# A change to a kernel

A Trainium2 kernel in raw Bass. Each change is traced through the code before it is run; then its result is given, and at the end why.

## The inputs

From the reference program:

~~~python
D_MODEL = 1024
BATCH = 1
SEQ = 512
DEPTH = 1
DEC_BATCH = 8
DEC_SEQ = 4
PAST_LEN = 4096
PAGE_SIZE = 128
MIX_WIDTH = D_MODEL
POOL_WIDTH = MIX_WIDTH // 2
POOL_WINDOWS = (2, 4, 8, 16)
POOL_GROUPS = len(POOL_WINDOWS)
POOL_GROUP_DIM = POOL_WIDTH // POOL_GROUPS
POOL_BUF = max(POOL_WINDOWS) - 1
SGU_WIDTH = MIX_WIDTH - POOL_WIDTH
SGU_HEADS = 4
SGU_HEAD_DIM = SGU_WIDTH // SGU_HEADS
CHUNK = 128
IN_WIDTH = POOL_WIDTH + 2 * SGU_WIDTH
N_EXPERTS = 32
TOP_K = 4
D_FF = D_MODEL
SWIGLU_LIMIT = 7.0
SWIGLU_ALPHA = 1.702
MOE_BLOCK = 128
PLE_DIM = 256
RMS_EPS = 1e-6
LN_EPS = 1e-5
kernel_name = "hybrid_pool_sgu_moe_decoder_step"
_drawn_inputs = setup_inputs
def setup_inputs(seed: int = 0) -> dict:
    key = jax.random.key(seed)
    ks = jax.random.split(key, 32)
    f32 = jnp.float32
    nrm = lambda k, shape, scale: jax.random.normal(k, shape, f32) * scale
    return {
        "x_prompt": nrm(ks[0], (BATCH, SEQ, D_MODEL), 1.0),
        "x_sample": nrm(ks[1], (DEC_BATCH, DEC_SEQ, D_MODEL), 1.0),
        "state_pool": nrm(ks[2], (DEPTH, DEC_BATCH, POOL_BUF, POOL_WIDTH), 1.0),
        "p_prompt": nrm(ks[3], (DEPTH, BATCH, SEQ, PLE_DIM), 1.0),
        "p_sample": nrm(ks[4], (DEPTH, DEC_BATCH, DEC_SEQ, PLE_DIM), 1.0),
        "norm_mix": 1.0 + nrm(ks[5], (DEPTH, D_MODEL), 0.01),
        "w_in": nrm(ks[6], (DEPTH, D_MODEL, IN_WIDTH), D_MODEL ** -0.5),
        "w_pool": nrm(ks[7], (DEPTH, POOL_GROUPS, POOL_GROUP_DIM, POOL_GROUP_DIM), POOL_GROUP_DIM ** -0.5),
        "pool_scale": 1.0 + nrm(ks[8], (DEPTH, POOL_GROUPS, POOL_GROUP_DIM), 0.1),
        "sgu_ln_g": 1.0 + nrm(ks[9], (DEPTH, SGU_HEADS, SGU_HEAD_DIM), 0.01),
        "sgu_ln_b": nrm(ks[10], (DEPTH, SGU_HEADS, SGU_HEAD_DIM), 0.01),
        "sgu_w": nrm(ks[11], (DEPTH, SGU_HEADS, CHUNK, CHUNK), CHUNK ** -0.5),
        "sgu_b": 1.0 + nrm(ks[12], (DEPTH, SGU_HEADS, CHUNK), 0.1),
        "w_out": nrm(ks[13], (DEPTH, MIX_WIDTH, D_MODEL), MIX_WIDTH ** -0.5),
        "norm_ffn": 1.0 + nrm(ks[14], (DEPTH, D_MODEL), 0.01),
        "w_router": nrm(ks[15], (DEPTH, D_MODEL, N_EXPERTS), D_MODEL ** -0.5),
        "b_router": nrm(ks[16], (DEPTH, N_EXPERTS), 0.01),
        "w_up": nrm(ks[17], (DEPTH, N_EXPERTS, D_MODEL, 2 * D_FF), D_MODEL ** -0.5),
        "b_up": nrm(ks[18], (DEPTH, N_EXPERTS, 2 * D_FF), 0.01),
        "w_down": nrm(ks[19], (DEPTH, N_EXPERTS, D_FF, D_MODEL), D_FF ** -0.5),
        "b_down": nrm(ks[20], (DEPTH, N_EXPERTS, D_MODEL), 0.01),
        "w_ple_gate": nrm(ks[21], (DEPTH, D_MODEL, D_MODEL), D_MODEL ** -0.5),
        "w_ple_proj": nrm(ks[22], (DEPTH, PLE_DIM, D_MODEL), PLE_DIM ** -0.5),
        "norm_final": 1.0 + nrm(ks[23], (D_MODEL,), 0.01),
    }
def setup_inputs(seed=0):
    import zlib
    import numpy as np
    out = dict(_drawn_inputs(seed))
    spreads = {}
    factors = {'sgu_ln_g': 19.588,
     'sgu_ln_b': 65.024,
     'b_up': 8.0,
     'b_down': 59.875,
     'norm_final': 194.799,
     'norm_mix': 2.748,
     'norm_ffn': 10.959,
     'b_router': 8.0}
    for name, (base, spread) in spreads.items():
        noise = np.random.default_rng([zlib.crc32(name.encode()), seed]).standard_normal(out[name].shape)
        drawn = base * np.exp(spread * noise) if base else spread * noise
        out[name] = __import__('jax').numpy.asarray(drawn.astype(out[name].dtype))
    for name, factor in factors.items():
        out[name] = (out[name] * factor).astype(out[name].dtype)
    return out
~~~

## The kernel

This version passes the check below. Parts that the changes do not touch are left out, as marked.

~~~python
# ... lines 1 to 3 stand in the diff
F32 = mybir.dt.float32
F32R = mybir.dt.float32r
I32 = mybir.dt.int32
U32 = mybir.dt.uint32
ALU = mybir.AluOpType
ACT = mybir.ActivationFunctionType
AX = mybir.AxisListType
P = 128
RING = 6
SPLIT = 3
UP_CHUNKS = 8
# ... lines 15 to 18 left out
def build(nc, x_prompt, x_sample, state_pool, p_prompt, p_sample, norm_mix, w_in, w_pool, pool_scale,
# ... lines 20 to 22 left out
    SEQ, D = x_prompt.shape[1:]
    DB, DS = x_sample.shape[:2]
    NS = DB * DS
    T = SEQ + NS
    TT = SEQ // P + 1
    LAST = TT - 1
# ... lines 29 to 31 left out
    G = PW // P
# ... lines 33 to 37 left out
    E = w_router.shape[2]
    FF = w_down.shape[2]
# ... lines 40 to 42 left out
    OVER = T * TOPK // P - 1
    NBLK = E + OVER + 2
    LEAD = 16
    SB = LEAD + DS
# ... lines 47 to 52 stand in the diff
    dn_dram = w_down.rearrange("a e (c j p) n -> (a e c) p j n", p=P, j=2)
    ctx = ExitStack()
    with ctx:
        def sb(name, shape, dt=F32, scope=ctx):
            return scope.enter_context(nc.sbuf_tensor(name, shape, dt))
        def sem(name):
            return ctx.enter_context(nc.semaphore(name))
# ... lines 60 to 71 left out
        block_iota = sb("block_iota", [P, NBLK])
# ... lines 73 to 94 stand in the diff
        gates = sb("gates", [P, TT, 4, E])
        with ExitStack() as s:
# ... lines 97 to 135 left out
        with ExitStack() as s:
# ... lines 137 to 144 left out
            with ExitStack() as s2:
# ... lines 146 to 148 left out
                junk = sb("junk", [P, D], scope=s2)
            mix_lo = sb("mix_lo", [P, KD - 1, T], F32R, scope=s)
            xn2 = sb("xn2", [P, D], scope=s)
# ... lines 152 to 158 stand in the diff
                sumB = sb("sumB", [P, EXT], scope=s2)
                diff = sb("diff", [P, T], scope=s2)
                gated = sb("gated", [P, T], scope=s2)
# ... lines 162 to 207 left out
            before = sb("before", [P, P], scope=s)
# ... lines 209 to 216 left out
            expert_iota = sb("expert_iota", [P, E], scope=s)
# ... lines 218 to 220 left out
            two = sb("two", [P, 2, E], scope=s)
# ... lines 222 to 226 left out
        with ExitStack() as s:
            w_hi = sb("w_hi", [P, SPLIT, 2 * FF], F32R, scope=s)
            w_lo = sb("w_lo", [P, SPLIT, 2 * FF], F32R, scope=s)
            lin = sb("lin", [P, FF], scope=s)
# ... lines 231 to 235 left out
            glu = sb("glu", [P, FF], scope=s)
            route_tmp = sb("route_tmp", [P, TT, TOPK, E], scope=s)
# ... lines 238 to 245 stand in the diff
            sb("unused_rows", [P, 2, D], scope=s)
# ... lines 247 to 252 left out
            sb("bias_picks", [P, 2, P], scope=s)
# ... lines 254 to 260 left out
        HT = T // 2
# ... lines 262 to 266 left out
        ps = ctx.enter_context(nc.psum_tensor("ps", [P, 8, 512], F32))
# ... lines 268 to 283 left out
        def banks(name):
            n = 2 * (JOB[name] % 4)
            return ps[:, n:n + 2, :]
        h2_banks = ps[:, 4:6, :]
        logits_bank = ps[:, 6, :]
# ... lines 289 to 295 stand in the diff
        def w_out_part(k):
# ... lines 297 to 313 left out
        ld = {n: sem("ld_" + n) for n in (
# ... lines 315 to 317 left out
        s_const = sem("constants_made")
# ... lines 319 to 335 left out
        s_top = sem("tops")
# ... lines 337 to 344 stand in the diff
        s_hi = sem("chunk_hi")
# ... lines 346 to 366 left out
        s_pTp = sem("p_transposed")
# ... lines 368 to 375 stand in the diff
        s_picks = sem("picks_ready")
# ... lines 377 to 383 left out
        s_plep = sem("embedding_done")
        s_ple = sem("embedding_copied")
        s_code = sem("row_codes_ready")
        s_stage = sem("columns_staged")
        s_gather = sem("x_rows_landed")
# ... lines 389 to 395 stand in the diff
        s_act = sem("activation_ready")
# ... lines 397 to 399 left out
        s_y = sem("y_rows_ready")
        s_scat = sem("y_rows_stored")
        s_xzero = sem("x_rows_zeroed")
# ... lines 403 to 429 left out
        gu = ps[:, 0:4, :].rearrange("p a b -> p (a b)")
        dn = ps[:, 4:6, :].rearrange("p a b -> p (a b)")
        tp = ps[:, 6:8, :].rearrange("p a b -> p (a b)")
        def wait_lo(eng, J, s):
            eng.wait_ge(s_lo, STEP_CHUNKS * J + s + 1)
# ... lines 435 to 441 stand in the diff
        def wait_hi(eng, J, s):
            eng.wait_ge(s_hi, STEP_CHUNKS * J + s + 1)
        def wait_split_used(eng, used, J, s):
            if not (isinstance(J, int) and STEP_CHUNKS * J + s < SPLIT):
                eng.wait_ge(used, STEP_CHUNKS * J + s - SPLIT + 1)
# ... lines 447 to 454 left out
        def _(sp):
# ... lines 456 to 507 left out
            def load_dn(J, s, e, c):
                raw_free(J, s)
# ... lines 510 to 516 stand in the diff
                    load_dn(J, 2 * UP_CHUNKS + c, e_dn, c)
            sp.wait_ge(s_mix, 2 * G)
            sp.wait_ge(s_out, 16)
            for t in range(TT):
# ... lines 521 to 523 left out
                if t == LAST:
                    sp.wait_ge(s_outa, 1)
# ... lines 526 to 531 stand in the diff
                if c == FIRST_GATHER:
                    sp.wait_ge(s_gather, 16)
# ... lines 534 to 537 left out
            n_over = sp.value_load(over_i[0:1, 0:1], min_val=0, max_val=OVER)
            with sp.If(n_over > 0):
                with sp.Fori(0, OVER) as b:
                    with sp.If(b < n_over):
                        e_up = sp.value_load(block_expert_i[0:1, bass.ds(b + E, 1)], min_val=0, max_val=E - 1)
# ... lines 543 to 576 left out
        def _(pool):
            chain = [0]
            def link(ins):
                chain[0] += 1
                ins.then_inc(s_pchain, 1)
                pool.wait_ge(s_pchain, chain[0])
# ... lines 583 to 592 left out
            pool.affine_select(out=sgu_w_sb[:], in_=sgu_w_sb[:], compare_op=ALU.is_ge, fill=0.0, base=0,
                               pattern=[[0, G], [-1, P]], channel_multiplier=1).then_inc(s_wpart, 1)
            link(pool.memset(same_seq[:], 1.0))
            link(pool.affine_select(out=same_seq[:], in_=same_seq[:], compare_op=ALU.is_ge, fill=0.0, base=0,
                                    pattern=[[-DS, DB], [0, DS]], channel_multiplier=1))
            pool.affine_select(out=same_seq[:], in_=same_seq[:], compare_op=ALU.is_ge, fill=0.0, base=DS - 1,
                               pattern=[[DS, DB], [0, DS]], channel_multiplier=-1).then_inc(s_wpart, 1)
            pool.memset(ext[:, :, 0:LEAD], 0.0).then_inc(s_ext0, 1)
            pool.memset(ext[:, :, LEAD + SEQ:], 0.0).then_inc(s_ext0, 1)
            link(pool.iota(pos_iota[:], pattern=[[1, LEAD]], base=1, channel_multiplier=0,
                           allow_small_or_imprecise_dtypes=True))
# ... lines 604 to 607 left out
            pool.affine_select(out=before[:], in_=before[:], compare_op=ALU.is_gt, fill=0.0, base=0,
                               pattern=[[1, P]], channel_multiplier=-1).then_inc(s_const, 1)
            pool.iota(expert_iota[:], pattern=[[1, E]], base=0, channel_multiplier=0,
                      allow_small_or_imprecise_dtypes=True).then_inc(s_const, 1)
            pool.iota(slot_iota[:], pattern=[[1, P]], base=0, channel_multiplier=0,
                      allow_small_or_imprecise_dtypes=True).then_inc(s_const, 1)
            pool.iota(block_iota[:], pattern=[[1, NBLK]], base=0, channel_multiplier=0,
                      allow_small_or_imprecise_dtypes=True).then_inc(s_const, 1)
            link(pool.iota(row_code[:], pattern=[[TOPK * P, TT], [1, TOPK]], base=-NO_ROW, channel_multiplier=TOPK,
# ... lines 617 to 627 stand in the diff
# ... lines 628 to 630 left out
            for g in range(G):
# ... lines 632 to 637 left out
                for i in range(g + 1):
# ... lines 639 to 641 left out
                    ins = pool.tensor_tensor(dst[:, lo:EXT], src[:, lo:EXT], src[:, lo - sh:EXT - sh], ALU.add)
# ... lines 643 to 648 left out
# ... lines 649 to 658 stand in the diff
                pool.tensor_tensor(rstd2[:, t:t + 1], var2[:, t:t + 1], half_neg[:, 0:1], ALU.pow).then_inc(s_rstd, 1)
            last_token = pool.to_reg(T - 1)
            last_row = pool.to_reg(T * TOPK - 1)
            def gather(u, col):
                used = u if isinstance(u, int) else pool.to_reg(u)
                pool.wait_ge(s_xzero, 1)
                if not (isinstance(u, int) and u == 0):
                    pool.wait_ge(s_xtp, used)
                for t in range(TT):
                    pool.wait_ge(s_xrow[t], 16)
                pool.indirect_dma_start(x_rows[:], None, xn_dram[:, :], bass.IndirectOffsetOnAxis(ap=col, axis=0),
                                        bounds_check=last_token, oob_is_err=False).then_inc(s_gather, 16)
            def scatter(u):
                ready = u + 1 if isinstance(u, int) else pool.to_reg(u + 1)
                pool.wait_ge(s_y, 1)
                pool.wait_ge(s_stage, ready)
                pool.wait_ge(s_y, ready)
# ... lines 676 to 689 stand in the diff
            with pool.Fori(2, E - 1) as J:
                step(J)
            with pool.If(n_over > 0):
# ... lines 693 to 701 left out
        def _(act):
# ... lines 703 to 762 left out
            for g in range(G):
                name = ("u", g)
                if g == LASTG:
                    act.wait_ge(ld["w_out"], 16)
                    act.wait_ge(s_pout, 16 * POOL_STORES)
                    act.activation(w_out_hi0[:], w_out_a[:, 0], ACT.Copy).then_inc(s_woh, 1)
                    act.activation(w_out_hi1[:], w_out_a[:, 1], ACT.Copy).then_inc(s_woh, 1)
# ... lines 770 to 776 left out
# ... lines 777 to 786 stand in the diff
            def square2(t):
                act.wait_ge(s_outd, t + 1)
# ... lines 789 to 797 stand in the diff
                               accum_out=exp_sum[:, t:t + 1]).then_inc(s_exp, 1)
            bias_high()
            for t in range(TT):
                square2(t)
                if t < LAST:
# ... lines 803 to 805 left out
                    act.activation(h2T[:], h2_banks.rearrange("p a (b n) -> p (a b) n", n=P), ACT.Copy).then_inc(s_h2d, 1)
# ... lines 807 to 813 left out
            def hi_part(J, s):
# ... lines 815 to 818 left out
                act.activation(w_hi[:, s % SPLIT, :], raw[:, slot(s), :], ACT.Copy).then_inc(s_hi, 1)
# ... lines 820 to 824 left out
# ... lines 825 to 832 stand in the diff
            def aT_high(u):
                act.wait_ge(s_atp, u + 1)
                act.activation(aT_hi[:].rearrange("p k n -> p (k n)"), tp, ACT.Copy).then_inc(s_ahi, 1)
            def swish(u):
                act.wait_ge(s_glu, u + 1)
                act.activation(glu[:], glu[:], ACT.Gelu_apprx_sigmoid).then_inc(s_gs, 1)
            def y_out(u, chunks):
                act.wait_ge(s_lused, chunks)
                if not (isinstance(u, int) and u == 0):
                    act.wait_ge(s_scat, 16 * u)
                act.activation(y_rows[:], dn, ACT.Copy).then_inc(s_y, 1)
            def step(J, first=False):
                for x in range(STEP_CHUNKS):
# ... lines 846 to 854 stand in the diff
# ... lines 855 to 861 left out
            act.activation(gatesT[:], gates_banks.rearrange("p a n -> p (a n)")[:, 0:T], ACT.Copy).then_inc(s_gthi, 1)
            act.wait_ge(s_lused, UP_CHUNKS)
# ... lines 864 to 867 left out
            n_over = act.value_load(over_i[0:1, 0:1], min_val=0, max_val=OVER)
# ... lines 869 to 875 left out
            def gate_high(c):
                wait_landed(act, J, STEP_CHUNKS + c)
                act.activation(gate_hi[c][:].rearrange("p j n -> p (j n)"), raw[:, slot(c), :], ACT.Copy).then_inc(s_ghi, 1)
            hi_part(J, UP_CHUNKS)
            hi_part(J, UP_CHUNKS + 1)
            act.wait_ge(s_lused, J * STEP_CHUNKS + UP_CHUNKS)
            aT_high(J)
            y_out(n_over + (E - 2), J * STEP_CHUNKS + UP_CHUNKS)
            hi_part(J, UP_CHUNKS + 2)
            hi_part(J, UP_CHUNKS + 3)
# ... lines 886 to 892 stand in the diff
                               ACT.Copy).then_inc(s_ple, 1)
            gate_high(0)
            gate_high(1)
            ple_out(1)
# ... lines 897 to 905 stand in the diff
                    act.wait_ge(s_gmm, i - 1)
                n = NT[TORD[i]]
                act.activation(x2T_hi[:, i % 2, :, 0:n],
                               x2_bank(i).rearrange("p a (b n) -> p (a b) n", n=P)[:, :, 0:n], ACT.Copy).then_inc(s_x2h, 1)
# ... lines 910 to 946 left out
        def _(pe):
# ... lines 948 to 1054 left out
            for g in range(G):
# ... lines 1056 to 1060 left out
                    gating_products(g)
# ... lines 1062 to 1068 stand in the diff
                last = part == 2 and ks[-1] == KD - 1
                if first:
# ... lines 1071 to 1168 left out
            pe.wait_ge(ld["p"], 32)
            pe.wait_ge(s_outd, LAST)
            for t in range(LAST):
                for k in range(KP):
                    mm = pe.transpose(ps[:, k, t * P:(t + 1) * P], p_sb[:, t, k * P:(k + 1) * P], ident[:])
            mm.then_inc(s_pTp, 1)
            h2_transposes(LAST)
# ... lines 1176 to 1184 stand in the diff
                return mm
# ... lines 1186 to 1193 left out
            mm.then_inc(s_cntp, 1)
# ... lines 1195 to 1201 stand in the diff
                mm.then_inc(s_gTp, 1)
            def over_slots():
                pe.wait_ge(s_y, 2)
# ... lines 1205 to 1219 left out
            def a_transposes(u):
                pe.wait_ge(s_act, u + 1)
                pe.wait_ge(s_xlo, u + 2)
# ... lines 1223 to 1235 stand in the diff
            def lo_products(J, s, out, parts, last):
                wait_lo(pe, J, s)
                for k, (xh, xl, base, width) in enumerate(parts):
                    for c in range(0, width, 512):
# ... lines 1240 to 1264 stand in the diff
                hi_products(J, s, *dn_args(c), fresh=(c == 0))
            def dn_lo(J, s, c):
                lo_products(J, s, *dn_args(c), c == DN_CHUNKS - 1)
            def dn_start(u):
                pe.wait_ge(s_ahi, u + 1)
                pe.wait_ge(s_alo, u + 1)
                if not (isinstance(u, int) and u == 0):
                    pe.wait_ge(s_y, u)
# ... lines 1273 to 1279 stand in the diff
                        dn_lo(J, UP_CHUNKS - 1, DN_CHUNKS - 1)
# ... lines 1281 to 1283 left out
                        over_slots()
# ... lines 1285 to 1291 stand in the diff
                    dn_hi(J, 2 * UP_CHUNKS + c, c)
                    if c > 0:
                        dn_lo(J, 2 * UP_CHUNKS + c - 1, c - 1)
# ... lines 1295 to 1307 stand in the diff
            for c in range(UP_CHUNKS):
                up_hi(0, c, c, late_low=int(c == 0))
# ... lines 1310 to 1312 left out
                    gates_transposes()
# ... lines 1314 to 1321 stand in the diff
            pe.wait_ge(s_route, 1)
            n_over = pe.value_load(over_i[0:1, 0:1], min_val=0, max_val=OVER)
# ... lines 1324 to 1332 left out
            def b_down_sum(j):
                t = BORD[j]
                if j > 0:
# ... lines 1336 to 1346 stand in the diff
            dn_start(J)
            for c in range(DN_CHUNKS):
                dn_hi(J, UP_CHUNKS + c, c)
                if c > 0:
                    dn_lo(J, UP_CHUNKS + c - 1, c - 1)
            dn_lo(J, UP_CHUNKS + DN_CHUNKS - 1, DN_CHUNKS - 1)
            tail_embedding(2)
# ... lines 1354 to 1359 stand in the diff
            b_down_sum(4)
            def x2_transposes(i):
# ... lines 1362 to 1367 stand in the diff
                    pe.wait_ge(s_bd, TT)
# ... lines 1369 to 1372 left out
            def gate_products(i, x, rows, b, w, start=False, stop=False):
                for k in range(KD):
                    cols = slice(b * 512, (b + 1) * 512)
                    mm = pe.matmul(gate_bank(i)[0:rows, b, :], x[:, i % 2, k, 0:rows],
                                   gate_hi[k // 2][:, k % 2, cols] if w == "hi" else gate_lo[:, k, cols],
                                   start=(start and k == 0), stop=(stop and k == KD - 1), skip_group_check=True)
                return mm
            x2_transposes(0)
# ... lines 1381 to 1387 stand in the diff
            gate_products(0, x2T_hi, NS, 0, "lo", stop=True)
# ... lines 1389 to 1409 left out
        def _(dve):
            chain = [0]
            def link(ins):
                chain[0] += 1
                ins.then_inc(s_chain, 1)
                dve.wait_ge(s_chain, chain[0])
# ... lines 1416 to 1427 left out
            def x_low(t):
                dve.wait_ge(s_xh, t + 1)
                cols = slice(t * P, t * P + NT[t])
                ins = dve.tensor_tensor(xTl[:, :, cols], banks(("xT", t)).rearrange("p a (b n) -> p (a b) n", n=P)[:, :, 0:NT[t]],
# ... lines 1432 to 1541 left out
            for h in range(G):
                few = bank(name)[0:NS, h * DS:(h + 1) * DS].rearrange("p (o s) -> p o s", o=1).to_broadcast([NS, DB, DS])
                ins = dve.tensor_tensor(block_w[0:NS, h, :].rearrange("p (b s) -> p b s", b=DB), few, same_seq[0:NS], ALU.mult)
# ... lines 1545 to 1591 left out
            def ranks(t):
# ... lines 1593 to 1597 left out
                link(dve.tensor_reduce(pos[:, t, :], route_tmp[:, t], AX.X, ALU.add))
                dve.tensor_tensor(picks[:, :, t, :], slot_iota[:].rearrange("p (o n) -> p o n", o=1).to_broadcast([P, TOPK, P]),
# ... lines 1600 to 1623 stand in the diff
# ... lines 1624 to 1626 left out
                for b in range(2):
                    x = resid[0:NT[i], i, b * 512:(b + 1) * 512]
                    ins = dve.tensor_tensor(x, x, out_banks(i)[0:NT[i], b, :], ALU.add)
# ... lines 1630 to 1687 left out
            dve.tensor_copy(block_expert[:, 0:E], expert_iota[:])
            lo_part(0, 0)
# ... lines 1690 to 1696 stand in the diff
                ins.then_inc(s_chain, 1)
                dve.wait_ge(s_chain, moe["base"] + moe["n"])
            def stage_scatter(u):
                if not (isinstance(u, int) and u == 0):
                    dve.wait_ge(s_scat, 16 * u)
                return dve.tensor_copy(scatter_col[:], code_of[:, bass.ds(u, 1)])
            def stage(J):
# ... lines 1704 to 1713 stand in the diff
                                  ALU.subtract).then_inc(s_xlo, 1)
            def aT_low(u):
                dve.wait_ge(s_ahi, u + 1)
                dve.tensor_tensor(aT_lo[:].rearrange("p k n -> p (k n)"), tp, aT_hi[:].rearrange("p k n -> p (k n)").bitcast(F32),
# ... lines 1718 to 1729 stand in the diff
                if x == 2:
                    mlink(dve.tensor_reduce(over_block[:], route_tmp[:], AX.X, ALU.add))
# ... lines 1732 to 1754 left out
            def step(J, first=False, second=False, over=False):
                for x in range(STEP_CHUNKS):
# ... lines 1757 to 1767 left out
                    if x == 6:
# ... lines 1769 to 1777 stand in the diff
# ... lines 1778 to 1783 left out
                if c == 6:
# ... lines 1785 to 1814 stand in the diff
# ... lines 1815 to 1817 left out
                dve.tensor_tensor(resid[0:n, t, :], resid[0:n, t, :], pair(BD_BANK[j])[0:n].rearrange("p a n -> p (a n)"),
                                  ALU.add).then_inc(s_bd, 1)
            def gate_low(c):
                dve.wait_ge(s_ghi, c + 1)
                dve.tensor_tensor(gate_lo[:, 2 * c:2 * c + 2, :].rearrange("p j n -> p (j n)"), raw[:, slot(c), :],
                                  gate_hi[c][:].rearrange("p j n -> p (j n)").bitcast(F32), ALU.subtract).then_inc(s_glo, 1)
# ... lines 1824 to 1841 left out
            def combine(i, ks=range(TOPK)):
# ... lines 1843 to 1846 left out
                for k in ks:
                    if k % 2 == 0:
                        dve.wait_ge(s_yk[i % YB][k // 2], 16 * (i // YB + 1))
                    ins = dve.scalar_tensor_tensor(out=x, in0=yk[:, k, :], scalar=topw[0:n, t, k:k + 1], in1=x,
# ... lines 1851 to 1929 left out
        args.append(nc.dram_tensor(f"out_{i}_dram", shape, _mybir.dt.from_np(_np.dtype("float32")), kind="ExternalOutput").ap())
# ... lines 1931 to 1933 left out
~~~

## The check

Each version is built for the chip and then run in the instruction-level simulator with its race detector on. The run must end, and the outputs must be finite and agree with the reference within bounds. A version can fail by a data race, a semaphore race, a deadlock, NaN or inf, wrong values, a read of memory that it has not written, or a refusal by the build. The simulator fills memory that was never written with NaN and refuses most reads of bytes that still belong to an earlier tile.

## Change 1, to the kernel above

~~~diff
--- before.py
+++ after.py
@@ -1,3 +1,4 @@
+import math
 from contextlib import ExitStack
 import concourse.bass as bass
 from concourse import mybir
@@ -47,6 +48,7 @@
     EXT = LEAD + SEQ + DB * SB
     NORM_EPS, LN_EPS = 1e-6, 1e-5
     LIMIT, ALPHA = 7.0, 1.702
+    GLU_LIMIT = LIMIT / (1.0 + math.exp(-ALPHA * LIMIT))
     xn_dram = nc.dram_tensor("xn_rows", [T, D], F32, kind="Internal").ap()
     y4_dram = nc.dram_tensor("expert_rows", [T * TOPK, D], F32, kind="Internal").ap()
     up_dram = w_up.rearrange("a e (c p) n -> (a e c) p n", p=P)
@@ -73,22 +75,23 @@
         block_expert = sb("block_expert", [P, NBLK])
         block_expert_i = sb("block_expert_i", [P, NBLK], I32)
         over_i = sb("over_i", [P, 1], I32)
-        cur_expert = sb("cur_expert", [P, 1])
-        bias_row = sb("bias_row", [P, 1])
         half_neg = sb("half_neg", [P, 16])
         with ExitStack() as s:
             w_out_hi1 = sb("w_out_hi1", [P, D], F32R, scope=s)
+        with ExitStack() as s:
+            bias_rows = sb("bias_rows", [P, FF], scope=s)
         ple0 = sb("ple0", [P, D])
         with ExitStack() as s:
             xTh = sb("xTh", [P, KD, T], F32R, scope=s)
         with ExitStack() as s:
-            bias_hl = sb("bias_hl", [P, 2 * FF + D], F32R, scope=s)
+            up_bias = sb("up_bias", [P, 2 * FF], scope=s)
+            bias_hl = sb("bias_hl", [P, D], F32R, scope=s)
         with ExitStack() as s:
             gate_hi3 = sb("gate_hi3", [P, 2, D], F32R, scope=s)
-        sb("bias_hl_up", [P, 2 * FF])
+        sb("up_bias_kept", [P, 2 * FF])
         with ExitStack() as s:
             junk_t = sb("junk_t", [P, D], scope=s)
-        sb("bias_hl_dn", [P, D])
+        sb("bias_hl_kept", [P, D])
         with ExitStack() as s:
             ple1 = sb("ple1", [P, D], scope=s)
         x_rows = sb("x_rows", [P, D])
@@ -152,7 +155,7 @@
             h2T = sb("h2T", [P, KD, P], scope=s)
             sb("rest_of_junk", [P, 4 * D + KD // 2 * PW - (KD - 1) * T - 2 * D], scope=s)
             with ExitStack() as s2:
-                bias_raw = sb("bias_raw", [P, 2 * FF + D], scope=s2)
+                bias_raw = sb("bias_raw", [P, D], scope=s2)
             with ExitStack() as s2:
                 v_sb = sb("v_sb", [P, TT, SG], scope=s2)
                 sumA = sb("sumA", [P, EXT], scope=s2)
@@ -238,8 +241,7 @@
             over_rows = sb("over_rows", [P, TT, TOPK, OVER + 2], F32R, scope=s)
             over_hits = sb("over_hits", [P, TT, TOPK, OVER + 2], scope=s)
             assert FF >= TT * TOPK * (E + OVER + 2)
-            oh_up = sb("oh_up", [P, P], F32R, scope=s)
-            sb("unused_picks", [P, P], scope=s)
+            sb("unused_picks", [P, 2 * P], scope=s)
             over_picks_b = sb("over_picks_b", [P, 2, TT, P], F32R, scope=s)
         with ExitStack() as s:
             ple_rest = sb("ple_rest", [P, TT - 2, D], scope=s)
@@ -289,7 +291,6 @@
         rank_bank = ps[:, 7, :]
         count_cols = ps[:, 6, 2 * E:3 * E]
         slot_cols = ps[:, 2, 0:E]
-        ple_banks = ps[:, 4:6, :]
         gates_banks = ps[:, 4:6, :]
         def slot(s):
             return (s + 2) % RING
@@ -337,8 +338,12 @@
         s_exp = sem("exps")
         s_mask = sem("masks")
         s_route = sem("routing_ready")
-        s_bias_hi = sem("bias_hi")
-        s_bias = sem("bias_table")
+        s_bias_hi = sem("down_bias_hi")
+        s_bias = sem("down_bias_lo")
+        s_brow = sem("up_bias_rows_landed")
+        s_bg = sem("glu_bias_spread")
+        s_bl = sem("lin_bias_spread")
+        s_clip = sem("lin_clipped")
         s_bzero = sem("bias_table_zeroed")
         s_out = sem("outputs_stored")
         ring = [sem(f"raw_landed_{i}") for i in range(RING)]
@@ -368,8 +373,6 @@
         s_pTd = sem("pT_copied")
         s_slp = sem("slots_summed")
         s_sld = sem("slots_read")
-        s_ple0p = sem("first_embedding_done")
-        s_ple0d = sem("first_embedding_copied")
         s_gTp = sem("gates_transposed")
         s_gTd = sem("gatesT_ready")
         s_overd = sem("over_slots_read")
@@ -389,7 +392,6 @@
         s_xtp = sem("x_transposed")
         s_xhi = sem("xT_hi_ready")
         s_xlo = sem("xT_lo_ready")
-        s_oh = sem("bias_picks_ready")
         s_glu = sem("glu_ready")
         s_lin = sem("lin_ready")
         s_gs = sem("swish_ready")
@@ -435,7 +437,8 @@
         over_sum = ps[:, 4, 0:OVER + 2]
         TORD = (LAST, *range(LAST))
         BORD = (0, LAST, *range(1, LAST))
-        PLE_BANK = {1: 0, 2: 0, 3: 6, 4: 0}
+        PORD = (1, 2, 3, 0, 4)
+        PLE_BANK = {1: 0, 2: 0, 3: 6, 0: 4, 4: 0}
         BD_BANK = (2, 2, 2, 2, 6)
         def pair(n):
             return ps[:, n:n + 2, :]
@@ -510,7 +513,15 @@
                 sp.dma_start(raw[:, slot(s), :].rearrange("p (j n) -> p j n", j=2),
                              dn_dram[bass.ds(e * DN_CHUNKS + c, 1), :, :, :].rearrange(
                                  "a p j n -> p (a j) n")).then_inc(ring[s % RING], 16)
+            b_up_rows = b_up.rearrange("a e (h n) -> (a e h) n", h=2)
+            def load_bias(u, e):
+                if not (isinstance(u, int) and u == 0):
+                    sp.wait_ge(s_bl, sp.to_reg(u))
+                for h in range(2):
+                    sp.dma_start(bias_rows[32 * h:32 * h + 1, :],
+                                 b_up_rows[bass.ds(2 * e + h, 1), :]).then_inc(s_brow, 16)
             def step(J, e_up, e_dn):
+                load_bias(J + 1, e_up)
                 for c in range(UP_CHUNKS):
                     load_up(J, UP_CHUNKS + c, e_up, c)
                 for c in range(DN_CHUNKS):
@@ -526,6 +537,7 @@
                     load(w_proj_sb[:], w_ple_proj.rearrange("a (k p) n -> p (a k) n", p=P), "ple")
                     for c in range(4):
                         load_up(0, c, 0, c)
+                    load_bias(0, 0)
                 sp.wait_ge(s_xn, TT + t + 1)
                 sp.dma_start(xn_dram[t * P:t * P + NT[t], :], xn2[0:NT[t], :]).then_inc(s_xrow[t], 16)
             for c in range(4, UP_CHUNKS):
@@ -617,11 +629,7 @@
                            allow_small_or_imprecise_dtypes=True))
             for rest in range(NS, P, NS):
                 link(pool.memset(row_code[rest:rest + NS, LAST, :], 0.0))
-            link(pool.iota(bias_row[:], pattern=[[0, 1]], base=0, channel_multiplier=1,
-                           allow_small_or_imprecise_dtypes=True))
-            link(pool.tensor_scalar(bias_row[E:2 * E, :], bias_row[E:2 * E, :], float(E), None, ALU.subtract))
-            pool.tensor_scalar(bias_row[2 * E:P, :], bias_row[2 * E:P, :], 1000.0, None, ALU.add).then_inc(s_const, 1)
-            pool.wait_ge(s_const, 11)
+            pool.wait_ge(s_const, 10)
             for t in range(TT):
                 pool.wait_ge(s_lnv, t + 1)
                 pool.tensor_tensor(ln_rstd[0:NT[t], t, :], ln_var[0:NT[t], t, :], half_neg[0:NT[t], 0:G],
@@ -649,10 +657,8 @@
             pool.memset(x_rows[:], 0.0).then_inc(s_xzero, 1)
             pool.wait_ge(s_xzero, 1)
             pool.wait_ge(s_sum, G)
-            pool.memset(bias_hl[2 * E:P, 0:2 * FF].bitcast(F32), 0.0).then_inc(s_bzero, 1)
+            pool.memset(bias_hl[3 * E:P, :].bitcast(F32), 0.0).then_inc(s_bzero, 1)
             pool.wait_ge(s_bzero, 1)
-            pool.memset(bias_hl[3 * E:P, 2 * FF:].bitcast(F32), 0.0).then_inc(s_bzero, 1)
-            pool.wait_ge(s_bzero, 2)
             pool.wait_ge(s_sum, G)
             for t in range(TT):
                 pool.wait_ge(s_var, TT + t + 1)
@@ -676,14 +682,26 @@
                 pool.indirect_dma_start(y4_dram[:, :], bass.IndirectOffsetOnAxis(ap=scatter_col[:, 0:1], axis=0),
                                         y_rows[:], None,
                                         bounds_check=last_row, oob_is_err=False).then_inc(s_scat, 16)
+            def spread_bias(u):
+                first = isinstance(u, int) and u == 0
+                pool.wait_ge(s_brow, 32 * u + 32 if isinstance(u, int) else pool.to_reg(32 * u + 32))
+                if not first:
+                    pool.wait_ge(s_glu, u if isinstance(u, int) else pool.to_reg(u))
+                pool.partition_broadcast(up_bias[:, 0:FF], bias_rows[0:1, :]).then_inc(s_bg, 1)
+                if not first:
+                    pool.wait_ge(s_lin, u if isinstance(u, int) else pool.to_reg(u))
+                pool.partition_broadcast(up_bias[:, FF:], bias_rows[32:33, :]).then_inc(s_bl, 1)
             def step(J):
+                spread_bias(J + 1)
                 pool.wait_ge(s_stage, J if isinstance(J, int) else pool.to_reg(J))
                 gather(J + 2, gather_col[:, 0:1])
                 scatter(J - 1)
             pool.wait_ge(s_code, 1)
             gather(0, token_of[:, 0:1])
+            spread_bias(0)
             gather(1, token_of[:, 1:2])
             gather(2, token_of[:, 2:3])
+            spread_bias(1)
             step(1)
             pool.wait_ge(s_route, 1)
             n_over = pool.value_load(over_i[0:1, 0:1], min_val=0, max_val=OVER)
@@ -777,10 +795,8 @@
             act.activation(w_out_hi23[:], w_out_a[:, 2:4], ACT.Copy).then_inc(s_woh, 1)
             act.wait_ge(s_mix, 2 * G)
             act.wait_ge(s_out, 16)
-            for i in range(2):
-                act.dma_start(bias_raw[i * E:(i + 1) * E, 0:2 * FF], b_up[0]).then_inc(ld["bias"], 16)
             for i in range(3):
-                act.dma_start(bias_raw[i * E:(i + 1) * E, 2 * FF:], b_down[0]).then_inc(ld["bias"], 16)
+                act.dma_start(bias_raw[i * E:(i + 1) * E, :], b_down[0]).then_inc(ld["bias"], 16)
             for i in range(2):
                 act.wait_ge(ld[("w_out2", "w_out3")[i]], 16)
                 act.activation(w_out_hi_b[:, 2 * i:2 * i + 2], w_out_b[:, 2 * i:2 * i + 2], ACT.Copy).then_inc(s_woh, 1)
@@ -789,9 +805,8 @@
                 act.wait_ge(s_sq, TT + t)
                 act.activation(junk2[:], resid[:, t, :], ACT.Square, accum_out=sq2[:, t:t + 1]).then_inc(s_sq, 1)
             def bias_high():
-                act.wait_ge(ld["bias"], 80)
-                act.activation(bias_hl[0:2 * E, 0:2 * FF], bias_raw[0:2 * E, 0:2 * FF], ACT.Copy)
-                act.activation(bias_hl[0:3 * E, 2 * FF:], bias_raw[0:3 * E, 2 * FF:], ACT.Copy).then_inc(s_bias_hi, 1)
+                act.wait_ge(ld["bias"], 48)
+                act.activation(bias_hl[0:3 * E, :], bias_raw[0:3 * E, :], ACT.Copy).then_inc(s_bias_hi, 1)
             def exponentials(t):
                 act.wait_ge(s_top, t + 1)
                 act.activation(exps[:, t, :], top8[:, t, 0:TOPK], ACT.Exp, bias=neg_max[:, t:t + 1],
@@ -825,8 +840,6 @@
             hi_part(0, 0)
             hi_part(0, 1)
             hi_part(0, 2)
-            act.wait_ge(s_ple0p, 1)
-            act.activation(ple0[:, 512:], ple_banks[:, 1, :], ACT.Copy).then_inc(s_ple0d, 1)
             def xT_high(u):
                 act.wait_ge(s_xtp, u + 1)
                 act.activation(xT_hi[:].rearrange("p k n -> p (k n)"), tp, ACT.Copy).then_inc(s_xhi, 1)
@@ -846,9 +859,6 @@
                     hi_part(J, UP_CHUNKS + x)
                     if x == 0 and first:
                         swish(0)
-                    if x == 1 and first:
-                        act.wait_ge(s_ple0p, 2)
-                        act.activation(ple0[:, 0:512], ple_banks[:, 0, :], ACT.Copy).then_inc(s_ple0d, 1)
                     if x == 2 and not first:
                         y_out(J - 1, STEP_CHUNKS * J + UP_CHUNKS)
                     if x == 4:
@@ -886,7 +896,7 @@
             act.wait_ge(s_act, n_over + E)
             act.wait_ge(s_xlo, n_over + (E + 1))
             def ple_out(t):
-                act.wait_ge(s_plep, t)
+                act.wait_ge(s_plep, PORD.index(t) + 1)
                 if t == 1:
                     act.wait_ge(s_gather, 16 * n_over + 16 * (E + 1))
                 act.activation(ple[t][0:NT[t]], pair(PLE_BANK[t])[0:NT[t]].rearrange("p a n -> p (a n)"),
@@ -897,9 +907,8 @@
             gate_high(2)
             y_out(J, J * STEP_CHUNKS + STEP_CHUNKS)
             gate_high(3)
-            ple_out(2)
-            ple_out(3)
-            ple_out(4)
+            for t in PORD[1:]:
+                ple_out(t)
             def x2_high(i):
                 act.wait_ge(s_x2tp, i + 1)
                 if i >= 2:
@@ -1062,7 +1071,7 @@
                 if g == LASTG - 1:
                     gating_products(LASTG)
             pe.wait_ge(ld["router"], 32)
-            pe.wait_ge(s_const, 11)
+            pe.wait_ge(s_const, 10)
             def out_part(i, ks, part):
                 n = NT[i]
                 first = part == 0 and ks[0] == 0
@@ -1176,9 +1185,9 @@
             for k in range(KP):
                 mm = pe.transpose(ps[:, 3, k * NS:(k + 1) * NS], p_sb[0:NS, LAST, k * P:(k + 1) * P], ident[0:NS, 0:NS])
             mm.then_inc(s_pTp, 1)
-            def embedding(out, t, bs=(0, 1)):
+            def embedding(out, t):
                 pe.wait_ge(ld["ple"], 16)
-                for b in bs:
+                for b in range(2):
                     for k in range(KP):
                         mm = pe.matmul(out[0:NT[t], b, :], pT[:, k, t * P:t * P + NT[t]], w_proj_sb[:, k, b * 512:(b + 1) * 512],
                                        start=(k == 0), stop=(k == KP - 1))
@@ -1195,7 +1204,6 @@
             slots(LAST)
             def gates_transposes():
                 pe.wait_ge(s_gates, 1)
-                pe.wait_ge(s_ple0d, 1)
                 for t in range(TT):
                     mm = pe.transpose(gates_banks[:, t // 4, (t % 4) * P:(t % 4) * P + NT[t]],
                                       gates[0:NT[t], t].rearrange("p g e -> p (g e)"), ident[0:NT[t], 0:NT[t]])
@@ -1223,13 +1231,15 @@
                 for k in range(KD):
                     mm = pe.transpose(tp[:, k * P:(k + 1) * P], lin[:, k * P:(k + 1) * P], ident[:])
                 mm.then_inc(s_atp, 1)
-            def hi_products(J, s, out, parts, fresh=False, late_low=0):
+            def hi_products(J, s, out, parts, fresh=False, late_low=0, lin_free=None):
                 wait_hi(pe, J, s)
                 for xs in (0, 1):
                     if xs == 1 and late_low:
                         pe.wait_ge(s_xlo, late_low)
                     for xh, xl, base, width in parts:
                         for c in range(0, width, 512):
+                            if xs == 0 and c == FF and lin_free is not None:
+                                pe.wait_ge(s_lin, lin_free)
                             mm = pe.matmul(out[:, c:c + 512], (xh, xl)[xs], w_hi[:, s % SPLIT, base + c:base + c + 512],
                                            start=(fresh and xs == 0 and base == 0), stop=False, skip_group_check=True)
                 mm.then_inc(s_hused, 1)
@@ -1240,25 +1250,17 @@
                         mm = pe.matmul(out[:, c:c + 512], xh, w_lo[:, s % SPLIT, base + c:base + c + 512],
                                        start=False, stop=last and k == len(parts) - 1, skip_group_check=True)
                 mm.then_inc(s_lused, 1)
-            def up_bias(u, half):
-                if half == 0:
-                    pe.wait_ge(s_oh, u + 1)
-                for c in range(half * FF, (half + 1) * FF, 512):
-                    pe.matmul(gu[:, c:c + 512], oh_up[:], bias_hl[:, c:c + 512], start=True, stop=False, skip_group_check=True)
             def up_start(u, late_low=False):
                 pe.wait_ge(s_xhi, u + 1)
                 if not late_low:
                     pe.wait_ge(s_xlo, u + 1)
                 pe.wait_ge(s_glu, u)
-                up_bias(u, 0)
-                pe.wait_ge(s_lin, u)
-                up_bias(u, 1)
             def up_args(c):
                 return gu, [(xT_hi[:, c, :], xT_lo[:, c, :], 0, 2 * FF)]
             def dn_args(c):
                 return dn, [(aT_hi[:, 2 * c + j, :], aT_lo[:, 2 * c + j, :], j * D, D) for j in range(2)]
-            def up_hi(J, s, c, late_low=0):
-                hi_products(J, s, *up_args(c), late_low=late_low)
+            def up_hi(J, s, c, late_low=0, lin_free=None):
+                hi_products(J, s, *up_args(c), fresh=(c == 0), late_low=late_low, lin_free=lin_free)
             def up_lo(J, s, c):
                 lo_products(J, s, *up_args(c), c == UP_CHUNKS - 1)
             def dn_hi(J, s, c):
@@ -1273,7 +1275,7 @@
             def step(J, first=False, over=False):
                 up_start(J + 1, late_low=first)
                 for c in range(UP_CHUNKS):
-                    up_hi(J, UP_CHUNKS + c, c, late_low=J + 2 if first and c == 0 else 0)
+                    up_hi(J, UP_CHUNKS + c, c, late_low=J + 2 if first and c == 0 else 0, lin_free=J + 1 if c == 0 else None)
                     if c > 0:
                         up_lo(J, UP_CHUNKS + c - 1, c - 1)
                     elif not first:
@@ -1285,7 +1287,7 @@
                 for c in range(DN_CHUNKS):
                     if c == 0:
                         if first:
-                            pe.wait_ge(s_ple0d, 2)
+                            pe.wait_ge(s_gTd, 1)
                         if over:
                             pe.wait_ge(s_overd, 1)
                         dn_start(J)
@@ -1295,13 +1297,10 @@
                     else:
                         up_lo(J, 2 * UP_CHUNKS - 1, UP_CHUNKS - 1)
                         x_transposes(J + 2)
-            pe.wait_ge(s_bias, 2)
-            pe.wait_ge(s_bzero, 2)
+            pe.wait_ge(s_bias, 1)
+            pe.wait_ge(s_bzero, 1)
             pe.wait_ge(s_sld, 1)
             pe.wait_ge(s_pTd, 2)
-            up_bias(0, 0)
-            up_bias(0, 1)
-            embedding(ple_banks, 0, bs=(1,)).then_inc(s_ple0p, 1)
             pe.wait_ge(s_cntd, 1)
             x_transposes(0)
             pe.wait_ge(s_xhi, 1)
@@ -1314,8 +1313,6 @@
                 if c == UP_CHUNKS - 2:
                     x_transposes(1)
             up_lo(0, UP_CHUNKS - 1, UP_CHUNKS - 1)
-            pe.wait_ge(s_gTd, 1)
-            embedding(ple_banks, 0, bs=(0,)).then_inc(s_ple0p, 1)
             step(0, first=True)
             step(1)
             step(2, over=True)
@@ -1336,11 +1333,13 @@
                     pe.wait_ge(s_bd, j if BD_BANK[j] == 2 else j - 1)
                 for b in range(2):
                     mm = pe.matmul(pair(BD_BANK[j])[0:NT[t], b, :], gatesT[:, t * P:t * P + NT[t]],
-                                   bias_hl[:, 2 * FF + b * 512:2 * FF + (b + 1) * 512], start=True, stop=True)
+                                   bias_hl[:, b * 512:(b + 1) * 512], start=True, stop=True)
                 mm.then_inc(s_bdp, 1)
             def tail_embedding(t):
-                if t > 1:
-                    pe.wait_ge(s_ple, t - 1 if t == 2 else t - 2)
+                if t in (2, 4):
+                    pe.wait_ge(s_ple, PORD.index(t - 2 if t == 4 else 1) + 1)
+                if t == 0:
+                    pe.wait_ge(s_y, n_over + E)
                 embedding(pair(PLE_BANK[t]), t).then_inc(s_plep, 1)
             tail_embedding(1)
             b_down_sum(0)
@@ -1354,6 +1353,7 @@
             b_down_sum(1)
             tail_embedding(3)
             b_down_sum(2)
+            tail_embedding(0)
             tail_embedding(4)
             b_down_sum(3)
             pe.wait_ge(s_ple, 3)
@@ -1362,6 +1362,8 @@
                 t = TORD[i]
                 n = NT[t]
                 pe.wait_ge(s_comb, i + 1)
+                if i == 0:
+                    pe.wait_ge(s_ple, PORD.index(0) + 1)
                 if i >= 2:
                     pe.wait_ge(s_x2l, i - 1)
                 elif i == 1:
@@ -1381,7 +1383,7 @@
             pe.wait_ge(s_x2h, 1)
             pe.wait_ge(s_x2l, 1)
             pe.wait_ge(s_ghi, DN_CHUNKS)
-            pe.wait_ge(s_ple, LAST)
+            pe.wait_ge(s_ple, TT)
             for b in range(2):
                 gate_products(0, x2T_hi, 2 * NS, b, "hi", start=True)
             pe.wait_ge(s_glo, DN_CHUNKS)
@@ -1600,24 +1602,19 @@
                                   pos[:, t, :].rearrange("p (k o) -> p k o", o=1).to_broadcast([P, TOPK, P]),
                                   ALU.is_equal).then_inc(s_picks, 1)
             dve.wait_ge(ld["gain2"], 16)
-            dve.wait_ge(s_const, 11)
+            dve.wait_ge(s_const, 10)
             dve.wait_ge(ld["router"], 32)
             dve.tensor_tensor(w_router_sb[:], w_router_sb[:], gain2T[:].rearrange("p (k o) -> p k o", o=1).to_broadcast([P, KD, E]),
                               ALU.mult).then_inc(s_wr, 1)
             dve.tensor_copy(ones_r[:], ones[:])
             dve.tensor_copy(before_r[:], before[:])
             dve.tensor_tensor(mask0[:, 0, :], ones[:, 0:E], ones[:, 0:E], ALU.subtract)
-            link(dve.tensor_copy(cur_expert[:], expert_iota[:, 0:1]))
-            dve.tensor_scalar(oh_up[:], bias_row[:, 0:1].to_broadcast([P, P]), cur_expert[:, 0:1], None,
-                              ALU.is_equal).then_inc(s_oh, 1)
             w_out_low(4)
             w_out_low(5)
             dve.wait_ge(s_bias_hi, 1)
-            dve.wait_ge(s_bzero, 2)
-            dve.tensor_tensor(bias_hl[E:2 * E, 0:2 * FF], bias_raw[E:2 * E, 0:2 * FF],
-                              bias_hl[E:2 * E, 0:2 * FF].bitcast(F32), ALU.subtract).then_inc(s_bias, 1)
-            dve.tensor_tensor(bias_hl[2 * E:3 * E, 2 * FF:], bias_raw[2 * E:3 * E, 2 * FF:],
-                              bias_hl[2 * E:3 * E, 2 * FF:].bitcast(F32), ALU.subtract).then_inc(s_bias, 1)
+            dve.wait_ge(s_bzero, 1)
+            dve.tensor_tensor(bias_hl[2 * E:3 * E, :], bias_raw[2 * E:3 * E, :],
+                              bias_hl[2 * E:3 * E, :].bitcast(F32), ALU.subtract).then_inc(s_bias, 1)
             for i in range(TT):
                 if i > 0:
                     logits_top(i - 1)
@@ -1690,7 +1687,6 @@
             dve.wait_ge(s_xhi, 1)
             dve.tensor_tensor(xT_lo[:].rearrange("p k n -> p (k n)"), tp, xT_hi[:].rearrange("p k n -> p (k n)").bitcast(F32),
                               ALU.subtract).then_inc(s_xlo, 1)
-            LINKS = 1
             moe = {"base": 0, "n": 0}
             def mlink(ins):
                 moe["n"] += 1
@@ -1704,10 +1700,6 @@
                 dve.wait_ge(s_gather, 16 * J + 48)
                 dve.tensor_copy(gather_col[:], token_of[:, bass.ds(J + 3, 1)])
                 stage_scatter(J).then_inc(s_stage, 1)
-            def bias_picks(u):
-                mlink(dve.tensor_copy(cur_expert[:], block_expert[:, bass.ds(u, 1)]))
-                dve.tensor_scalar(oh_up[:], bias_row[:, 0:1].to_broadcast([P, P]), cur_expert[:, 0:1], None,
-                                  ALU.is_equal).then_inc(s_oh, 1)
             def xT_low(u):
                 dve.wait_ge(s_xhi, u + 1)
                 dve.tensor_tensor(xT_lo[:].rearrange("p k n -> p (k n)"), tp, xT_hi[:].rearrange("p k n -> p (k n)").bitcast(F32),
@@ -1718,12 +1710,18 @@
                                   ALU.subtract).then_inc(s_alo, 1)
             def clamps(u, chunks):
                 dve.wait_ge(s_lused, chunks)
-                dve.tensor_scalar(glu[:], gu[:, 0:FF], LIMIT, None, ALU.min).then_inc(s_glu, 1)
-                dve.tensor_scalar(lin[:], gu[:, FF:], LIMIT, -LIMIT, ALU.min, ALU.max).then_inc(s_lin, 1)
+                dve.wait_ge(s_bg, u + 1)
+                dve.tensor_tensor(glu[:], gu[:, 0:FF], up_bias[:, 0:FF], ALU.add).then_inc(s_glu, 1)
+                dve.wait_ge(s_bl, u + 1)
+                dve.scalar_tensor_tensor(out=lin[:], in0=gu[:, FF:], scalar=1.0, in1=up_bias[:, FF:], op0=ALU.add,
+                                         op1=ALU.add).then_inc(s_lin, 1)
+            def clip(u):
+                dve.wait_ge(s_lin, u + 1)
+                dve.tensor_scalar(lin[:], lin[:], 1.0 + LIMIT, 1.0 - LIMIT, ALU.min, ALU.max).then_inc(s_clip, 1)
             def activation(u):
                 dve.wait_ge(s_gs, u + 1)
-                dve.wait_ge(s_lin, u + 1)
-                dve.scalar_tensor_tensor(out=lin[:], in0=lin[:], scalar=1.0, in1=glu[:], op0=ALU.add,
+                dve.wait_ge(s_clip, u + 1)
+                dve.scalar_tensor_tensor(out=lin[:], in0=glu[:], scalar=GLU_LIMIT, in1=lin[:], op0=ALU.min,
                                          op1=ALU.mult).then_inc(s_act, 1)
             over_cmp = route_tmp[:].rearrange("p t k e -> p (t k) e")[:, 0:OVER + 2, :]
             def over_routing(x):
@@ -1769,9 +1767,9 @@
                         stage(J)
                     if x == 9:
                         clamps(J + 1, STEP_CHUNKS * J + 2 * UP_CHUNKS)
-                        bias_picks(J + 2)
+                        xT_low(J + 2)
                     if x == 10:
-                        xT_low(J + 2)
+                        clip(J + 1)
                 activation(J + 1)
             moe["base"] = chain[0]
             for c in range(1, UP_CHUNKS):
@@ -1785,30 +1783,23 @@
                     dve.wait_ge(s_gthi, 1)
                     dve.tensor_tensor(gatesT[E:2 * E, :], gates_banks[E:2 * E].rearrange("p a n -> p (a n)")[:, 0:T],
                                       gatesT[E:2 * E, :].bitcast(F32), ALU.subtract).then_inc(s_gTd, 1)
-                if c == 3:
-                    bias_picks(1)
                 if c == 5:
                     mlink(dve.tensor_tensor(route_tmp[:], chosen[:],
                                             over_from[:].rearrange("p (o a e) -> p o a e", o=1, a=1).to_broadcast([P, TT, TOPK, E]),
                                             ALU.mult))
             clamps(0, UP_CHUNKS)
             xT_low(1)
+            clip(0)
             step(0, first=True)
             step(1, second=True)
             step(2, over=True)
-            before_steps = moe["base"] + moe["n"] - 3 * LINKS
             dve.wait_ge(s_route, 1)
             n_over = dve.value_load(over_i[0:1, 0:1], min_val=0, max_val=OVER)
             with dve.Fori(3, E - 1) as J:
-                moe["base"] = J * LINKS + before_steps
-                moe["n"] = 0
                 step(J)
-                assert moe["n"] == LINKS
             with dve.If(n_over > 0):
                 with dve.Fori(0, OVER) as b:
                     with dve.If(b < n_over):
-                        moe["base"] = (b + (E - 1)) * LINKS + before_steps
-                        moe["n"] = 0
                         step(b + (E - 1))
             J = n_over + (E - 1)
             def b_down_add(j):
~~~

### Trace

1. Hunks, in order.
- `import math`, `GLU_LIMIT`.
- SBUF: `cur_expert`, `bias_row` go; `bias_rows` [P, FF] is new, scoped before `ple0`; `bias_hl` splits into `up_bias` [P, 2FF] F32 and `bias_hl` [P, D] F32R.
- `bias_raw` shrinks to [P, D]; `oh_up` goes; `ple_banks` goes.
- New semaphores `s_brow`, `s_bg`, `s_bl`, `s_clip`; `s_ple0p`, `s_ple0d`, `s_oh` go.
- `PORD`, `PLE_BANK[0] = 4`.
- SP: `load_bias` into partitions 0 and 32 of `bias_rows`.
- Pool: `s_const` 11 to 10; one memset; `spread_bias` with `partition_broadcast`.
- ACT: three bias DMAs, wait 48; early `ple0` copies go; `ple_out` in `PORD` order.
- PE: `up_bias` matmuls go; `fresh=(c == 0)`, `lin_free`; `s_gTd` wait; `tail_embedding(0)`; `s_ple` waits.
- DVE: bias added in `clamps`; `clip`; `activation` with `GLU_LIMIT`; `bias_picks` and `LINKS` go.

2. Sizes: E = 32, FF = D = 1024, T = 544, TT = 5, NS = 32, OVER = 544·4/128 − 1 = 16.

3. Aliasing. The scoped allocations free their bytes, so `w_out_hi1`, `bias_rows` and `ple0`, all 4096 bytes a partition, start at one address. `up_bias` sits under `up_bias_kept` with `xTh` and `gate_hi3`; `bias_hl` sits under `bias_hl_kept` with `junk_t`. Offsets equal the old column ranges, and two [P, 1] tiles leave, so space does not grow.

4. Does `load_bias(0, 0)` overwrite `w_out_hi1` while PE reads it? The call follows `sp.wait_ge(s_outa, 1)` under `t == LAST`, in the block of the first `load_up` calls. The increment of `s_outa` is in lines left out; the printed lines show the wait in front of the write and nothing against it.

5. Counts on `s_brow`. SP calls `load_bias(0, 0)`, then `load_bias(J + 1, e_up)` per step; each adds 2 × 16. Pool waits for 32u + 32: 32, 64, 96, and 1024 at u = 31. Can a later pair fill an earlier count? `load_bias(u)` first does `sp.wait_ge(s_bl, sp.to_reg(u))`, and `s_bl` reaches u only in `spread_bias(u − 1)`, after Pool passed its wait for 32u. One pair is in flight at a time, and each threshold is the full sum. The Trainium skill, DMA: Bandwidth & Descriptors, states that only the full count means landed data; that holds here.

6. Write after read on `bias_rows`. `spread_bias(u − 1)` reads row 0 in the first broadcast (`.then_inc(s_bg, 1)`) and row 32 in the second (`.then_inc(s_bl, 1)`). `load_bias(u)` rewrites both rows but waits on `s_bl` alone. Is the read of row 0 covered? For u − 1 ≥ 1, between the broadcasts stands `pool.wait_ge(s_lin, u − 1)`, which is met by the older `clamps(u − 2)` and says nothing of the first broadcast. The Trainium skill, GPSIMD Engine Reference, states that an instruction completes when all eight cores are done and that each core starts instruction N+1 only after its own share of N. Completion of the second broadcast therefore implies every core finished the first. The page's warning concerns reading what another core wrote; the second broadcast reads DMA-written row 32 and writes other columns. The edge closes on `s_bl`.

7. `up_bias` halves. Writer u waits `s_glu ≥ u` and `s_lin ≥ u`, the reads of `clamps(u − 1)`; `clamps(u)` waits `s_bg`, `s_bl ≥ u + 1`. For u = 0 no such wait exists, and the bytes last belonged to `xTh`. Pool passed `pool.wait_ge(s_sum, G)` and the `s_var` waits earlier, and `gather(0)` precedes. `gate_high(3)` writes `gate_hi3` there after `act.wait_ge(s_act, n_over + E)`, later than the last `clamps`.

8. Pool call order: `spread_bias(0)`, `spread_bias(1)`, `step(1)` gives u = 2, `Fori(2, 31)` gives 3 to 31, over steps continue. SP's steps J = 0.. give u = 1... The sequences agree. Cycle? `spread_bias(1)` follows `gather(2)`, which needs `s_xtp ≥ 2`, from `x_transposes(1)` inside PE's first up loop, and needs `s_glu ≥ 1` from `clamps(0)`, which needs `spread_bias(0)`, issued before. SP in step J blocks on `s_bl ≥ J + 1`; `spread_bias(J)` is the first thing in Pool's step J − 1 and needs `clamps(J − 1)` at x == 9 of DVE step J − 2, fed by chunks SP has already issued. `spread_bias(0)` follows `gather(0)`, which needs every `s_xrow[t]`; SP issues the last store right after `load_bias(0, 0)`, which has no wait. No cycle forms.

9. PSUM `gu`. `up_hi` at c == 0 sets `start` for xs == 0, base 0, on columns 0, 512, 1024, 1536: one start per bank 0 to 3. The Trainium skill, PSUM — Partial Sum Buffer, says a start clears bits over its own bank only, so the four groups stay apart. Banks 0, 1 wait `s_glu ≥ u` in `up_start`; banks 2, 3 wait `s_lin ≥ J + 1` at `c == FF`. For u = 0, `s_sld` and `s_pTd` waits remain before the first write.

10. DVE. `clamps` takes one PSUM input and one SBUF input from partition 0 in each op. `clip` waits on `s_lin` and `activation` on `s_clip` and `s_gs`, closing both same-engine reads. Arithmetic: clip(x + b + 1, −6, 8) equals clip(x + b, ±7) + 1. Old: f(min(g, 7)); new: min(f(g), f(7)) with f(7) = 7·sigmoid(11.914). f rises for positive g and is negative below 0, so the two agree up to table error.

11. `mlink` bookkeeping. With `bias_picks` gone, the remaining `mlink` calls are in the first loop, `over_routing` and `over_codes`, outside the hardware loops; `moe["base"] = chain[0]` stays and the counts run on.

12. `s_const`: one incrementing `tensor_scalar` leaves and all three waiters drop to 10. `ld["bias"]`: 3 × 16 = 48. `s_bias` and `s_bzero` each have one increment and waits of 1. Rows 0 to 95 of `bias_hl` come from ACT, of which DVE then rewrites rows 64 to 95, and rows 96 to 127 from the memset.

13. Tail. PE issues embeddings 1, 2, 3, 0, 4, matching `PORD` on ACT. Embedding 0 writes banks 4, 5 after `s_y ≥ n_over + E`, the last `y_out` read of `dn`; ACT issues that `y_out` before `ple_out(2)`. Embedding 4 waits `s_ple ≥ 2` for bank 0. Embedding 3 loses its `s_ple ≥ 1` wait, already passed at t = 2. `ple_out(0)` writes `ple0` over `bias_rows`, after `s_act ≥ n_over + E`, which follows the last broadcast through `s_bl`. `x2_transposes(0)` waits `s_ple ≥ 4` and the gate products wait `s_ple ≥ 5`. `dn` at the first step is guarded by `pe.wait_ge(s_gTd, 1)`, replacing the removed wait.

14. Legality of `partition_broadcast`: operands are SBUF fp32, starting at partitions 0 and 32, on Pool. What the builder demands of this instruction the Trainium skill does not say.

15. Weighing. No printed line yields a certain fault. The riskiest new access is the reload of `bias_rows[0:1]`, closed by `sp.wait_ge(s_bl, sp.to_reg(u))` through Pool's completion order; next comes the first load over `w_out_hi1` behind `s_outa`. A build refusal of the broadcast remains possible. The version is expected to pass.

Verdict before the run: it passes the check (chance of passing: 57 in 100).

### Result

The version failed with a data race.

~~~text
RaceCondition: Serialization hazard (Pool instruction with Q7 core 2 reading SBUF partitions 32-47 then Pool instruction with Q7 core 0 reading SBUF partitions 32-47): the earlier instruction completes at semaphore $209 >= 16 and engine Pool has only waited for $209 >= 0 when the current instruction issues; two Q7 cores both reading, or both writing, the same 16 SBUF partitions at the same time can corrupt data and hang the Pool engine (seen on trn2 hardware). Make the Pool engine wait for the earlier instruction's completion before it issues the current one.
Earlier instruction:
I-684 :  PL DMACopy wait:S[xn_rows_stored_4]>=16 out=[dt.float32@x_rows_set:[[1024, 128], [1, 1024]]] in=[dt.float32@xn_rows_set:[[1024, 544], [1, 1024]], dt.uint32@token_of_set:[[50, 128], [1, 1]], R[Pool_val_543_673]] queue=qPoolDynamic mode=Copy oob_is_err=False cce_op=AluOpType.bypass single_packet=False ant_dge_precooked=False  update:S[x_rows_landed]+=16
Current instruction:
I-687 :  PL PartitionBroadcast out=[dt.float32@up_bias_set+1024:[[2048, 128], [1, 1024]]] in=[dt.float32@bias_rows_set+32768:[[1024, 1], [1, 1024]]] isa_opcode=240 verify=True op_name=PartitionBroadcast _channels=128  update:S[lin_bias_spread]++1
~~~

## Trying a fix

I-684 is `gather(0)`: its offsets `token_of` span 128 partitions, so Q7 core 2 reads 32-47. I-687 is the second broadcast of `spread_bias(0)`; `bias_rows[32:33, :]` starts at partition 32, so core 0 reads 32-47. $209 is `s_gather`, 16 after that gather, and Pool has waited only for 0. The lin row's broadcast in the change set this off. Each later `spread_bias` likewise follows gathers and scatters whose offset columns core 2 reads, and a gather follows each broadcast. A repair has to keep them apart both ways. Gathers issued before `spread_bias(u)` number 1, 3, 3, then u + 1; scatters number u - 2 from u = 2. Waiting needs no new space, unlike a second staging tile at partition 0.

~~~diff
--- before.py
+++ after.py
@@ -691,5 +691,15 @@
                 if not first:
                     pool.wait_ge(s_lin, u if isinstance(u, int) else pool.to_reg(u))
+                if first:
+                    pool.wait_ge(s_gather, 16)
+                elif isinstance(u, int):
+                    pool.wait_ge(s_gather, 16 * max(u + 1, 3))
+                    if u > 2:
+                        pool.wait_ge(s_scat, 16 * (u - 2))
+                else:
+                    pool.wait_ge(s_gather, pool.to_reg(16 * u + 16))
+                    pool.wait_ge(s_scat, pool.to_reg(16 * u - 32))
                 pool.partition_broadcast(up_bias[:, FF:], bias_rows[32:33, :]).then_inc(s_bl, 1)
+                pool.wait_ge(s_bl, u + 1 if isinstance(u, int) else pool.to_reg(u + 1))
             def step(J):
                 spread_bias(J + 1)
~~~

Before each partition-32 broadcast every issued gather and scatter has landed, and no gather or scatter issues until that broadcast completes. Every new wait counts work Pool has already issued, so it adds no cycle, and no space changes. The risks are the counts in the left-out over steps, which likely continue `step` in order, more registers in Pool's loop, and a second fault hidden behind the first, such as the reload of row 0 guarded by `s_bl` alone. Passing is somewhat more likely than not. Chance of passing: 62 in 100.

The patched version passed the check.

The run confirms that the new waits clear the hazard; it was not run on a chip. The patch cures the fault: completion waits separate the partition-32 broadcast from Pool's gathers and scatters on both sides. It gives up the overlap of that broadcast with them, and keeps the whole change. One sentence of the try is too wide: `spread_bias(1)` and `spread_bias(2)` follow gathers only, as the try's own counts show, and scatters precede it only from u = 3. The wait in front, the wait behind and the over steps' counts, called likely because their lines are left out, were not tested alone.

## Why change 1 failed

The rule comes from the message: two Q7 cores that both read, or both write, the same 16 SBUF partitions at once can corrupt data and hang Pool, so Pool has to wait for the earlier instruction's completion. The hazard is real on trn2. Before the change, the printed Pool operands that start past partition 0, those of `row_code`, `bias_row` and `bias_hl`, were each followed by a completion wait through `link`, `s_const` or `s_bzero`.

The trace in hindsight. No step set the broadcasts against the Pool gather issued just before them. Step 7 says "`gather(0)` precedes", which is true but is used only for the old bytes of `xTh`, without asking whether the gather had finished. Step 8 lists Pool's call order but tests only for cycles. Step 6 narrows the hazard: "The page's warning concerns reading what another core wrote", so two reads by different cores were never considered. Step 14 notes operands "starting at partitions 0 and 32" and stops there. Step 15 is therefore false in "No printed line yields a certain fault", and it ranked the wrong access as riskiest. The reload of `bias_rows[0:1]` that it feared was left as it stood in the patched version, which passed. The counts of steps 2, 5 and 12 recount correctly.

To carry over. When a change adds or moves a Pool instruction, or removes a wait between two of them, and an SBUF operand of either starts at a partition other than 0, list the Pool instructions still in flight around it, before and after, indirect DMAs and their index columns included.
